# A change to a kernel

A Trainium2 kernel in raw Bass for eight cores. Each change is traced through the code before it is run; then its result is given, and at the end why.

## The inputs

From the reference program:

~~~python
D_MODEL = 1024
BATCH = 8
SEQ = 2048
DEPTH = 1
DEC_BATCH = 128
DEC_SEQ = 4
D_MIX = D_MODEL
MIX_A = D_MIX // 2
A_HEADS = 4
A_DK = MIX_A // A_HEADS
A_DV = MIX_A // A_HEADS
MIX_B = D_MIX - MIX_A
CONV_W = 31
D_IN = 4 * MIX_A + 2 * MIX_B
D_FF = ((8 * D_MODEL + 3 * 256 - 1) // (3 * 256)) * 256
D_PLE = 256
CHUNK = 32
EPS = 1e-6
def setup_inputs(seed: int = 0) -> dict:
    key = jax.random.key(seed)
    ks = jax.random.split(key, 24)
    f32 = jnp.float32
    def nrm(k, shape, scale):
        return jax.random.normal(k, shape, f32) * scale
    return {
        "x_prompt": nrm(ks[0], (BATCH, SEQ, D_MODEL), 1.0),
        "x_sample": nrm(ks[1], (DEC_BATCH, DEC_SEQ, D_MODEL), 1.0),
        "p_prompt": nrm(ks[2], (DEPTH, BATCH, SEQ, D_PLE), 1.0),
        "p_sample": nrm(ks[3], (DEPTH, DEC_BATCH, DEC_SEQ, D_PLE), 1.0),
        "state_hgrn": nrm(ks[4], (DEPTH, DEC_BATCH, A_HEADS, A_DK, A_DV), 0.5),
        "state_conv": nrm(ks[5], (DEPTH, DEC_BATCH, CONV_W - 1, MIX_B), 0.5),
        "norm_mix": 1.0 + nrm(ks[6], (DEPTH, D_MODEL), 0.02),
        "w_in": nrm(ks[7], (DEPTH, D_MODEL, D_IN), D_MODEL ** -0.5),
        "lb_logits": nrm(ks[8], (DEPTH + 1, MIX_A), 0.1),
        "hgrn_out_norm": 1.0 + nrm(ks[9], (DEPTH, A_DV), 0.02),
        "conv_dw": nrm(ks[10], (DEPTH, CONV_W, MIX_B), CONV_W ** -0.5),
        "conv_dw_bias": nrm(ks[11], (DEPTH, MIX_B), 0.02),
        "conv_ln_gain": 1.0 + nrm(ks[12], (DEPTH, MIX_B), 0.02),
        "conv_ln_bias": nrm(ks[13], (DEPTH, MIX_B), 0.02),
        "w_out": nrm(ks[14], (DEPTH, D_MIX, D_MODEL), D_MIX ** -0.5),
        "norm_ffn": 1.0 + nrm(ks[15], (DEPTH, D_MODEL), 0.02),
        "w_ffn_gate": nrm(ks[16], (DEPTH, D_MODEL, D_FF), D_MODEL ** -0.5),
        "w_ffn_up": nrm(ks[17], (DEPTH, D_MODEL, D_FF), D_MODEL ** -0.5),
        "w_ffn_down": nrm(ks[18], (DEPTH, D_FF, D_MODEL), D_FF ** -0.5),
        "norm_ple": 1.0 + nrm(ks[19], (DEPTH, D_MODEL), 0.02),
        "w_ple_gate": nrm(ks[20], (DEPTH, D_MODEL, D_MODEL), D_MODEL ** -0.5),
        "w_ple_proj": nrm(ks[21], (DEPTH, D_PLE, D_MODEL), D_PLE ** -0.5),
        "norm_final": 1.0 + nrm(ks[22], (D_MODEL,), 0.02),
    }
~~~

## The kernel

This version passes the check below. Parts that the changes do not touch are left out, as marked.

~~~python
from contextlib import ExitStack
import numpy as np
import concourse.bass as bass
import concourse.mybir as mybir
from concourse.bass_utils import run_bass_kernel_spmd
F32, BF16 = mybir.dt.float32, mybir.dt.bfloat16
AF = mybir.ActivationFunctionType
ALU = mybir.AluOpType
D = 1024
DFF = 2816
NSEQ = 16
TS = 64
# ... lines 13 to 74 left out
        before, self.tenant[i] = self.tenant[i], gone
# ... lines 76 to 80 left out
def build_once(counts, places, places_t):
# ... lines 82 to 173 left out
    yb = at("yb", 12288, [128, 3, D], F32)
    ybj = at("ybj", 12288, [128, 3, 2 * D], BF16)
    xn3 = [at("xn3_0", 24576, [128, D], BF16), at("xn3_1", 111616, [128, D], BF16)]
    xn3T = at("xn3T", 26624, [128, 2, 8, 128], BF16)
    ptok = at("ptok", 30720, [128, 2, 256], BF16)
    pT = at("pT", 31744, [128, 2, 2, 128], BF16)
    wpg = at("wpgs", 33792, [128, 2, 8, 512], BF16)
    wpp = at("wpps", 99328, [128, 2, D], BF16)
    gfin = at("gfin", 107520, [128, D], F32)
    off = [207104]
    def const_at(name, shape, dt):
        size = int(np.prod(shape[1:])) * (4 if dt == F32 else 2)
        here = at(name, off[0], shape, dt)
        off[0] += (size + 31) // 32 * 32
        assert BASE + off[0] <= 229344, off[0]
        return here
    ident_f = const_at("ident_f", [128, 128], F32)
    ident_b = const_at("ident_b", [128, 128], BF16)
    cmask = const_at("cmask", [128, 128], BF16)
    ones_b = const_at("ones_b", [128, 128], BF16)
    smask = const_at("smask", [64, 16, 4], BF16)
    seqmask = const_at("seqmask", [64, 16], F32)
    smtmp = at("smtmp", HID + 58368, [64, 16, 4], F32)
    vec = const_at("vec", [128, 64], F32)
    cw = const_at("cw", [128, 4, 31], F32)
    lbv = const_at("lbv", [128, 20], F32)
    epsT = const_at("epsT", [128, 1], F32)
    mhalf = const_at("mhalf", [128, 16], F32)
    ss = const_at("ss", [128, 4, NT], F32)
    sso = const_at("sso", [128, 16, 4], F32)
    em = const_at("em", [128, NG, 4, 4], F32)
    elm = const_at("elm", [128, NG, 4, 5], F32)
    gm = const_at("gm", [128, NG, 4, 4], F32)
    B = Banks([es.enter_context(nc.psum_tensor(f"pg{i}", [128, 512], F32)) for i in range(6)], places)
    P = Banks([es.enter_context(nc.psum_tensor(f"pt{i}", [128, 1024], BF16)) for i in range(2)], places_t)
    def rows(i):
        return 64 if i == 16 else 128
    def tok(i):
        return slice(128 * i, 128 * i + rows(i))
    def ksrc(w, c0, n):
        return w.rearrange("(kc p) n -> p kc n", p=128)[:, :, c0:c0 + n]
    def slot_of(j, which):
        return half_slots[which] if j == 5 else slots[2 * (j % 2) + which]
    def per_head(ap):
        return ap.rearrange("p (h t) -> p h t", t=TS)
    def sync(e):
        def load_x(i):
            if i >= 5:
                e.wait_ge(*W("xn1", i - 2))
            e.dma_start(out=xst[:rows(i), i % 2, :], in_=xs if i == 16 else xp[tok(i), :]).then_inc(*Dm("x_in%d" % (i % 2), i))
        def load_h(i):
            if i >= 3:
                e.wait_ge(*W("h1_out%d" % (i % 3), i - 3))
                e.wait_ge(*W("xn2", i - 3))
            e.dma_start(out=hst[:rows(i), i % 3, :], in_=xs if i == 16 else xp[tok(i), :]).then_inc(*Dm("h_in%d" % (i % 3), i))
        def store_h(i):
            e.wait_ge(*W("h1", i, 1))
            e.dma_start(out=h1s[tok(i), :], in_=hst[:rows(i), i % 3, :]).then_inc(*Dm("h1_out%d" % (i % 3), i))
        def store_x2(g, half):
            e.wait_ge(*W("x2st", 4 * g + 2 * half + 1))
            e.dma_start(out=x2s[g, half, :, :], in_=x2st[:].rearrange("p k t -> p (k t)")).then_inc(*Dm("x2_out", g, half))
        for i in range(3):
            e.dma_start(out=hst[:, i, :], in_=xp[tok(i), :]).then_inc(*Dm("h_in%d" % i, i))
        load_x(3)
        e.dma_start(out=vec[:], in_=vecs).then_inc(*Dm("c_vec"))
# ... lines 239 to 244 stand in the diff
                    if s == 0:
                        load_h(4 * g - 1)
                store_x2(g - 1, 0)
                store_x2(g - 1, 1)
# ... lines 249 to 256 stand in the diff
        e.wait_ge(*W("in_ps", 3, "v", 3))
        for g in range(3):
            e.wait_ge(*W("x2_out", g, 1))
            for half in range(2):
                c0 = g * 512 + half * 256
                e.dma_start(out=xn2T[:, :, c0:c0 + 256], in_=x2s[g, half, :, :].rearrange("p (k t) -> p k t", t=256)).then_inc(*Dm("x2_in%d" % g, half))
        e.dma_start(out=scs[:, 0:26, :], in_=sc[:, 4:30, :]).then_inc(*Dm("scs_copy"))
        def load_S0(h):
            if h < 2:
                e.wait_ge(*W("o_ps", 3, 3))
            else:
                e.wait_ge(*W("shs_out%d" % (h % 2), h - 2))
            e.dma_start(out=S0_in[:, h % 2, :, :], in_=sh[:, h, :, :].rearrange("i k v -> k i v")).then_inc(*Dm("S0_in%d" % (h % 2), h))
        def load_hist(g):
            if g < 2:
                e.wait_ge(*W("ct_ps", 15))
            else:
                e.wait_ge(*W("hist_ps", g - 2))
            e.dma_start(out=hist[:120, g % 2, :], in_=sc[4 * g:4 * g + 4, :, :].rearrange("i j c -> (i j) c")).then_inc(*Dm("hist_in%d" % (g % 2), g))
        load_S0(0)
        load_S0(1)
        load_hist(0)
        load_hist(1)
        store_h(12)
        load_h(15)
        store_h(13)
        load_h(16)
        store_h(14)
        store_h(15)
        for h in H4:
            e.wait_ge(*W("Yout", h))
            e.dma_start(out=shp[h], in_=Y[:, h, :]).then_inc(*Dm("shp_out"))
        load_hist(2)
        load_hist(3)
        e.wait_ge(*W("scp_sb"))
        e.dma_start(out=scp, in_=rt_p[:30, :]).then_inc(*Dm("scp_out"))
        e.wait_ge(*W("scs_sb"))
        for i in range(NSEQ):
            e.dma_start(out=scs[i, 26:30, :], in_=rt_s[4 * i:4 * i + 4, :]).then_inc(*Dm("scs_out"))
        for h in H4:
            e.wait_ge(*W("Sn_scaled", h, 3))
            e.dma_start(out=shs[:, h, :, :].rearrange("i k v -> k i v"), in_=S0_in[:, h % 2, :, :]).then_inc(*Dm("shs_out%d" % (h % 2), h))
            if h < 2:
                load_S0(h + 2)
        store_h(16)
        e.wait_ge(*W("ff_ps", LAST_OF[3], 1))
        e.dma_start(out=gfin[:], in_=nfin.partition_broadcast(128)).then_inc(*Dm("gfin"))
        def load_hd(i):
            if i < 4:
                e.wait_ge(*W("ff_ps", NU - 1, 1))
                for s in (range(3) if i == 0 else ()):
                    e.wait_ge(C.of("h1_out%d" % s), C.last("h1_out%d" % s))
            else:
                e.wait_ge(*W("y", i - 4))
            e.dma_start(out=hd[i % 4][:rows(i), :], in_=h1s[tok(i), :]).then_inc(*Dm("hd_in%d" % (i % 4), i))
        for i in range(4):
            load_hd(i)
        for i in range(NT):
            e.wait_ge(*W("y", i))
            e.dma_start(out=ys if i == 16 else yp[tok(i), :], in_=yb[:rows(i), i % 3, :]).then_inc(*Dm("y_out%d" % (i % 3), i))
            if i + 4 < NT:
                load_hd(i + 4)
        for name in ("scp_out", "scs_out", "scs_copy", "shs_out0", "shs_out1", "shp_out", "y_out0", "y_out1", "y_out2"):
            e.wait_ge(C.of(name), C.last(name))
# ... lines 321 to 459 left out
    def pe(e):
# ... lines 461 to 568 left out
        def cat_turn(g, c):
            pk = tbank(("ct", g, c), "cat", g, c)
            e.wait_ge(*W("ctok", g, c, 3))
            for h in H4:
                ins = e.transpose(out=pk[:, 128 * h:128 * h + 128], in_=ctok[:, c, 128 * h:128 * h + 128], identity=ident_b[:])
            ins.then_inc(*N("ct_ps", 4 * g + c))
# ... lines 575 to 671 left out
            bk2 = bank(("ln2S",), "varS")
            e.wait_ge(*W("zbS"))
            e.wait_ge(*W("sqzS"))
            for c in range(4):
                e.matmul(bk1[:, :TS], lhsT=ones_b[:], rhs=zbS[:, c, :], start=(c == 0), stop=(c == 3))
            for c in range(4):
                ins = e.matmul(bk2[:, :TS], lhsT=ones_b[:], rhs=sqzS[:, c, :], start=(c == 0), stop=(c == 3))
            ins.then_inc(*N("lnS_ps"))
            B.drop(("ln1S",))
            B.drop(("ln2S",))
        def samples(k_):
            if k_ == 7:
                k_turn_S()
            if k_ in (8, 9, 10, 11):
                hist_turn(k_ - 8)
            if k_ == 14:
                states_turn()
            if k_ in (8, 12, 16, 20):
                head_S((k_ - 8) // 4)
                states_S((k_ - 8) // 4, (0, 1))
            if k_ in (9, 13, 17, 21):
                states_S((k_ - 8) // 4, (2, 3))
            if k_ == 21:
                ln_S()
            elif k_ == 22:
                norms_S()
            elif k_ == 25:
                out_proj(16)
            elif k_ == 27:
                transposes(16, "x2T", "xn2T")
        e.wait_ge(*W("consts_first"))
        for s in range(4):
            transposes(s, "xT", "xnT")
        for name in IN_ORDER:
            in_block(0, name)
        e.wait_ge(*W("consts_all"))
        for g in range(NG):
            conv(g, 0)
            k_turn(g, 0)
            k_turn(g, 1)
            scores(g, 0)
            scores(g, 1)
            updates(g, 0)
            updates(g, 1)
            conv(g, 1)
            scores(g, 2)
            scores(g, 3)
            updates(g, 2)
            updates(g, 3)
            if g < 3:
                transposes(4 * g + 4, "xT", "xnT")
                transposes(4 * g + 5, "xT", "xnT")
            conv(g, 2)
            for h in H4:
                B.drop(("U", g, h))
            if g < 3:
                transposes(4 * g + 6, "xT", "xnT")
                transposes(4 * g + 7, "xT", "xnT")
            if g == 2:
                transposes(16, "xT", "xnT")
            for c in range(4):
                out_tile(g, c)
            conv(g, 3)
            if g < 3:
# ... lines 736 to 745 stand in the diff
                    out_proj(4 * g + s)
                in_block(g + 1, "cg")
                transposes(4 * g, "x2T", "x2st")
                transposes(4 * g + 1, "x2T", "x2st")
                in_block(g + 1, "ca")
                transposes(4 * g + 2, "x2T", "x2st")
                transposes(4 * g + 3, "x2T", "x2st")
                in_block(g + 1, "v")
        ln_stat(3, 0)
        ln_stat(3, 1)
        unit(0)
        ln_stat(3, 2)
        ln_stat(3, 3)
        unit(1)
        for c in range(4):
            cat_turn(3, c)
        for k_ in (2, 3, 4):
            unit(k_)
        for s in range(4):
            out_proj(12 + s)
        unit(5)
        transposes(12, "x2T", "xn2T")
        transposes(13, "x2T", "xn2T")
        unit(6)
        transposes(14, "x2T", "xn2T")
        transposes(15, "x2T", "xn2T")
        for k_ in range(7, NU):
            samples(k_)
            unit(k_)
        def down(i, half):
            r = rows(i)
            bk = bank(("dn", i, half), "h2", i, half)
            if i == 0 and half == 0:
                for b in range(3):
                    e.wait_ge(*W("w_d%d" % b))
            if half == 0:
                e.wait_ge(*W("hid", max(k_ for k_, (j, c, n) in enumerate(UNITS) if COLS[c][0] < 128 * i + r)))
            for k in range(22):
                ins = e.matmul(bk[:r, :], lhsT=hid[:, k, tok(i)], rhs=wd[:, k, 512 * half:512 * half + 512], start=(k == 0), stop=(k == 21))
            ins.then_inc(*N("dn_ps", i, half))
            B.drop(("dn", i, half))
        def turn3(i):
            r = rows(i)
            pk = tbank(("pT", i), "pT", i)
            e.wait_ge(*W("p_in%d" % (i % 2), i))
            for k in range(2):
                ins = e.transpose(out=pk[:, k * r:(k + 1) * r], in_=ptok[:r, i % 2, 128 * k:128 * k + 128], identity=ident_b[:r, :r])
            ins.then_inc(*N("pT_ps", i))
            pk = tbank(("x3T", i), "xn3T", i)
            e.wait_ge(*W("xn3", i))
            for k in range(8):
                ins = e.transpose(out=pk[:, k * r:(k + 1) * r], in_=xn3[i % 2][:r, 128 * k:128 * k + 128], identity=ident_b[:r, :r])
            ins.then_inc(*N("x3T_ps", i))
        def gates(i):
            r = rows(i)
            for half in range(2):
                bk = bank(("pg", i, half), "sig", i, half)
                if i == 0:
                    e.wait_ge(*W("w_pg%d" % half))
                e.wait_ge(*W("xn3T", i))
                for k in range(8):
                    ins = e.matmul(bk[:r, :], lhsT=xn3T[:, i % 2, k, :r], rhs=wpg[:, half, k, :], start=(k == 0), stop=(k == 7))
                ins.then_inc(*N("pg_ps", i, half))
                B.drop(("pg", i, half))
                bk = bank(("pp", i, half), "prod", i, half)
# ... lines 811 to 827 left out
    def act(e):
# ... lines 829 to 856 left out
        def x_square(i):
            square_sum(0, i, x_tile(i), W(("h_in%d" % i) if i < 3 else ("x_in%d" % (i % 2)), i))
# ... lines 859 to 921 left out
                e.wait_ge(*W("x2_out", g - 1, 1))
            a(X[:, h % 2, :], L[:, h, :], AF.Exp).then_inc(*N("E1", g, h))
            lv = L[:, h, :].rearrange("p (c t) -> p c t", t=128)
            a(elm[:, g, h, 1:5], lv[:, :, 127], AF.Exp)
            a(em[:, g, h, :], em[:, g, h, :], AF.Exp).then_inc(*N("edge", g, h))
            e.wait_ge(*W("edge", g, h))
            a(L[:, h, :], L[:, h, :], AF.Exp, -1.0, lbv[:, 8 + h:9 + h]).then_inc(*N("E2", g, h))
        e.preload_act_table_set(SILU_SET)
        x_square(0)
        x_square(1)
        x_norm(0)
        x_norm(1)
        x_square(2)
        x_norm(2)
        x_square(3)
        x_norm(3)
        e.wait_ge(*W("lb", 0))
        a(lbv[:, 12:16], lbv[:, 12:16], AF.Tanh, 0.5).then_inc(*N("lb_th"))
        e.wait_ge(*W("consts_all"))
        for g in range(NG):
            f_gate(g)
            if g == 3:
                sample_in("f", tS[:], AF.Tanh, 0.5)
            q_act(g)
            if g == 3:
                sample_in("q", qS[:], AF.Silu, 1.0)
            if g:
                for c in range(4):
                    ln_out(g - 1, c)
            og_act(g)
            if g == 3:
                sample_in("og", ogS[:], AF.Silu, 1.0)
            if g:
                i0 = 4 * g - 4
                h_square(i0)
                h_norm(i0)
                h_square(i0 + 1)
                h_norm(i0 + 1)
                h_square(i0 + 2)
                h_square(i0 + 3)
            cg_act(g)
            if g == 3:
                sample_in("cg", zS[:], AF.Tanh, 0.5)
            if g:
                h_norm(i0 + 2)
                h_norm(i0 + 3)
            e.preload_act_table_set(LN_SET)
            if g == 0:
                e.wait_ge(*W("lb", 2))
                a(lbv[:, 8:12], lbv[:, 4:8], AF.Ln).then_inc(*N("lnB"))
                e.wait_ge(*W("lnB"))
            for h in H4:
                e.wait_ge(*W("f", g, h))
                if g:
                    e.wait_ge(*W("out_ps", 4 * g - 1, 1))
                a(L[:, h, :], t[:, h, :], AF.Ln, lbv[:, 4 + h:5 + h], lbv[:, h:h + 1]).then_inc(*N("lf", g, h))
            if g == 3:
                for h in H4:
                    e.wait_ge(*W("fS"))
                    a(LS[:, h, :], tS[:, h, :], AF.Ln, lbv[:, 4 + h:5 + h], lbv[:, h:h + 1]).then_inc(*N("lfS", h))
            if g < 3:
                x_square(4 * g + 4)
                x_square(4 * g + 5)
            for h in H4:
                decays(g, h)
# ... lines 987 to 994 stand in the diff
                e.wait_ge(*W("E1S"))
                for h in H4:
                    a(LS[:, h, :], LS[:, h, :], AF.Exp, -1.0, lbv[:, 8 + h:9 + h]).then_inc(*N("E2S", h))
            for pr in range(2):
                e.wait_ge(*W("kt_ps", g, pr))
                a(ks[:, 2 * pr:2 * pr + 2, 0, :], P.at(("kt", g, pr))[:].rearrange("p (h t) -> p h t", t=512), AF.Copy).then_inc(*N("kt", g, pr))
            conv_out(g, 0)
            for h in (0, 1):
                Sb(g, h, 0)
# ... lines 1004 to 1009 stand in the diff
            for c in (1, 2, 3):
                for h in (2, 3):
                    Sb(g, h, c)
            if g < 3:
                x_norm(4 * g + 6)
                x_norm(4 * g + 7)
            if g == 2:
                x_square(16)
                x_norm(16)
            conv_out(g, 2)
            for c in range(4):
                i = 4 * g + c
                e.wait_ge(*W("o_ps", g, c))
                if i:
                    e.wait_ge(*W("sso", i - 1))
                a(sqo[:], B.at(("o", g, c))[:], AF.Square).then_inc(*N("sqo", i))
            z_square(g, 0)
            z_square(g, 1)
            conv_out(g, 3)
            z_square(g, 2)
            z_square(g, 3)
            e.wait_ge(*W("ln_use", g, 3))
            if g:
                e.wait_ge(*W("z_ln_p", g - 1, 3))
                e.wait_ge(*W("z_ln", g - 1, 1))
            a(lnA[:], B.at(("ln1", g))[:], AF.Square, 1.0 / 512).then_inc(*N("msq", g))
            e.wait_ge(*W("var", g))
            a(lnA[:], lnB[:], AF.Ln, 1.0, epsT[:]).then_inc(*N("rt_ln", g))
            e.wait_ge(*W("rt_ln", g))
            a(lnA[:], lnA[:], AF.Exp, -0.5).then_inc(*N("rs_ln", g))
            e.preload_act_table_set(SILU_SET)
        def unit(k_):
            j, col, n = UNITS[k_]
            c0, cn = COLS[col]
            if k_ == FIRST_OF[2]:
                for name in ("shs_out0", "shs_out1", "scs_out", "scp_out", "shp_out"):
                    e.wait_ge(C.of(name), C.last(name))
                e.wait_ge(*W("xn2T", 16))
                e.wait_ge(*W("zS"))
            e.wait_ge(*W("ff_ps", k_, 0))
            a(hid[:, 4 * j + n, c0:c0 + cn], B.at(("ff", k_, 0))[:, :cn], AF.Silu).then_inc(*N("gs", k_))
        def samples(k_):
            if k_ == 7:
                e.wait_ge(*W("ktS_ps"))
                e.wait_ge(*W("nkS"))
                a(ktokS[:TS, :], P.at(("ktS",))[:TS, 0:512], AF.Copy).then_inc(*N("ktS"))
            if k_ in (7, 11, 15, 19):
                h = (k_ - 7) // 4
                e.wait_ge(*W("S0_in%d" % (h % 2), h))
                if h:
                    e.wait_ge(*W("oS_ps", h - 1))
                a(S0b[:], S0_in[:, h % 2, :, :], AF.Copy).then_inc(*N("S0b", h))
            elif k_ == 20:
                e.wait_ge(*W("zS"))
                e.wait_ge(*W("scS_ps"))
                a(sqzS[:], zS[:], AF.Square).then_inc(*N("sqzS"))
            elif k_ == 21:
                e.wait_ge(*W("lnS_ps"))
                a(ABS[:, 0, :], B.at(("ln1S",))[:, :TS], AF.Square, 1.0 / 512).then_inc(*N("msqS"))
                e.wait_ge(*W("oS", 3))
                a(sqS[:], oS[:], AF.Square).then_inc(*N("sqoS"))
            elif k_ == 23:
                e.preload_act_table_set(LN_SET)
                e.wait_ge(*W("varS"))
                a(ABS[:, 0, :], ABS[:, 1, :], AF.Ln).then_inc(*N("rs_ln_ln"))
# ... lines 1075 to 1145 left out
    def dve(e):
# ... lines 1147 to 1166 left out
                e.wait_ge(*W("x2_out", i // 4, 0))
            turned(i, "x2T", x2st[:, :, 128 * (s % 2):128 * (s % 2) + 128], 8).then_inc(*N("x2st", i))
        def residual(i):
            r = rows(i)
            for half in range(2):
                e.wait_ge(*W("out_ps", i, half))
                e.wait_ge(*W("h_in%d" % (i % 3), i))
                sl = slice(512 * half, 512 * half + 512)
                e.tensor_tensor(out=hst[:r, i % 3, sl], in0=hst[:r, i % 3, sl], in1=B.at(("out", i, half))[:r, :], op=ALU.add).then_inc(*N("h1", i, half))
        def conv_in(g, c):
            e.wait_ge(*W("in_ps", g, "ca", c))
            e.wait_ge(*W("cg", g, c))
            if g:
                e.wait_ge(*W("u_tail", g - 1))
            ca = B.at(("ca", g, c))
            e.scalar_tensor_tensor(out=u[:, c, 30:542], in0=z[:, c, :], scalar=1.0, in1=ca[:], op0=ALU.add, op1=ALU.mult).then_inc(*N("u", g, c))
            C.also(("ca", g, c), "u", g, c)
            if g == 3:
                e.scalar_tensor_tensor(out=cst[:, c, 0:30], in0=z[:, c, 482:512], scalar=1.0, in1=ca[:, 482:512], op0=ALU.add, op1=ALU.mult).then_inc(*N("u_last", c))
                C.also(("ca", g, c), "u_last", c)
        def log_sums(g, h):
            e.wait_ge(*W("lf", g, h))
            e.tensor_tensor_scan(out=L[:, h, :], data0=mask[:], data1=L[:, h, :], initial=0.0, op0=ALU.mult, op1=ALU.add).then_inc(*N("b", g, h))
            lv = L[:, h, :].rearrange("p (c t) -> p c t", t=128)
            e.wait_ge(*W("b", g, h))
            e.tensor_copy(out=em[:, g, h, :], in_=lv[:, :, 63]).then_inc(*N("bm", g, h))
            e.wait_ge(*W("bm", g, h))
            e.tensor_tensor(out=lv, in0=lv, in1=em[:, g, h, :].unsqueeze(2).to_broadcast([128, 4, 128]), op=ALU.subtract).then_inc(*N("bc", g, h))
        def qk_head(g, h):
            e.wait_ge(*W("E1", g, h))
            e.wait_ge(*W("q", g, h))
            if h:
                e.wait_ge(*W("nk", g, h - 1))
            e.tensor_tensor(out=qk[:, h, 0, :], in0=q[:, h, :], in1=X[:, h % 2, :], op=ALU.mult).then_inc(*N("qd", g, h))
            e.wait_ge(*W("E2", g, h))
            e.scalar_tensor_tensor(out=qk[:, h, 1, :], in0=t[:, h, :], scalar=1.0, in1=L[:, h, :], op0=ALU.subtract, op1=ALU.mult).then_inc(*N("nk", g, h))
        def scores_out(g, h):
            e.wait_ge(*W("sc_ps", g, h))
            e.wait_ge(*W("qd", g, 3))
            e.tensor_tensor(out=scm[:, h, :].rearrange("p (c t) -> p c t", t=128), in0=B.at(("sc", g, h))[:].rearrange("p (c t) -> p c t", t=128),
                            in1=cmask[:].unsqueeze(1).to_broadcast([128, 4, 128]), op=ALU.mult).then_inc(*N("scm", g, h))
        def state_step(g, h, c):
            e.wait_ge(*W("U_ps", g, h))
            U = B.at(("U", g, h))[:, 128 * c:128 * c + 128]
            if g == 0 and c == 0:
                e.tensor_scalar(out=Y[:, h, :], in0=U, scalar1=-1.0, scalar2=None, op0=ALU.mult, op1=ALU.bypass).then_inc(*N("Y", g, h, c))
                return
            e.wait_ge(*W("Sb", g, h, c))
            e.wait_ge(*W("gm", g))
            e.wait_ge(*(W("Y", g, h, c - 1) if c else W("Y", g - 1, h, 3)))
            e.scalar_tensor_tensor(out=Y[:, h, :], in0=Y[:, h, :], scalar=gm[:, g, h, c:c + 1], in1=U, op0=ALU.mult, op1=ALU.subtract).then_inc(*N("Y", g, h, c))
        def head_sums(g, c):
            i = 4 * g + c
            e.wait_ge(*W("sqo", i))
            e.tensor_reduce(out=sso[:, i, :], in_=sqo[:].rearrange("p (h v) -> p h v", v=128), axis=mybir.AxisListType.X, op=ALU.add).then_inc(*N("sso", i))
        def head_out(g, c):
            i = 4 * g + c
            e.wait_ge(*W("rso", i))
            e.wait_ge(*W("og", g, c))
            e.wait_ge(*W("o_ps", g, 3))
            for h in H4:
                hs = slice(128 * h, 128 * h + 128)
                e.scalar_tensor_tensor(out=ctok[:, c, hs], in0=B.at(("o", g, c))[:, hs], scalar=sso[:, i, h:h + 1], in1=og[:, c, hs], op0=ALU.mult, op1=ALU.mult).then_inc(*N("ctok", g, c, h))
        def cat_out(g, c):
            e.wait_ge(*W("ct_ps", 4 * g + c))
# ... lines 1232 to 1242 stand in the diff
                e.wait_ge(*W("zb", g, c))
                e.wait_ge(*W("sqz", g, c))
                e.tensor_tensor(out=z[:, c, :], in0=z[:, c, :], in1=lnA[:], op=ALU.mult).then_inc(*N("z_rs_v", g, c))
            for c in (0, 1):
                e.wait_ge(*W("mr", g))
                e.wait_ge(*W("z_rs_v", g, c))
                e.tensor_tensor(out=z[:, c, :], in0=z[:, c, :], in1=lnB[:], op=ALU.subtract).then_inc(*N("z_ln", g, c))
        e.wait_ge(*W("c_vec"))
        e.tensor_tensor(out=lbv[:, 12:16], in0=vec[:, 33:37], in1=vec[:, 37:41], op=ALU.subtract).then_inc(*N("lb", 0))
        for i in range(4):
            x_turned(i)
        e.wait_ge(*W("lb_th"))
        e.tensor_scalar(out=lbv[:, 0:4], in0=lbv[:, 12:16], scalar1=0.25, scalar2=0.75, op0=ALU.mult, op1=ALU.add).then_inc(*N("lb", 1))
        e.tensor_scalar(out=lbv[:, 4:8], in0=lbv[:, 12:16], scalar1=-0.25, scalar2=0.25, op0=ALU.mult, op1=ALU.add).then_inc(*N("lb", 2))
        e.wait_ge(*W("consts_all"))
        for g in range(NG):
            if g:
                for s in range(4):
                    residual(4 * g - 4 + s)
                x2_turned(4 * g - 4)
                x2_turned(4 * g - 3)
            for c in range(4):
                conv_in(g, c)
            if g:
                x2_turned(4 * g - 2)
                x2_turned(4 * g - 1)
            if g == 3:
                e.wait_ge(*W("inS_ps", "ca"))
                e.wait_ge(*W("cgS"))
                e.scalar_tensor_tensor(out=cstS[:], in0=zS[:], scalar=1.0, in1=per_head(B.at(("ca", "S"))[:, 0:4 * TS]), op0=ALU.add, op1=ALU.mult).then_inc(*N("cstS"))
                C.also(("caS",), "cstS")
            for h in H4:
                log_sums(g, h)
            for s in range(4):
                e.wait_ge(*W("in_ps", g, "v", s))
                if g:
                    e.wait_ge(*W("o_ps", g - 1, 3))
                e.tensor_copy(out=V[:, s, :], in_=B.at(("v", g, s))[:]).then_inc(*N("v", g, s))
            if g == 3:
                e.wait_ge(*W("inS_ps", "v"))
                e.tensor_copy(out=VS[:TS, :], in_=B.at(("v", "S"))[:TS, :]).then_inc(*N("vS"))
                e.wait_ge(*W("cstS"))
                e.tensor_scalar(out=ufs[:, :, :, 30:34], in0=cstS[:].rearrange("p c (i t) -> p c i t", t=4), scalar1=0.5, scalar2=None, op0=ALU.mult, op1=ALU.bypass).then_inc(*N("ufs_new"))
                lv = LS[:].rearrange("p h (i t) -> p (h i) t", t=4)
                e.wait_ge(*W("lfS", 3))
                for j in range(3):
                    if j:
                        e.wait_ge(*W("bS", j - 1))
                    e.tensor_tensor(out=lv[:, :, j + 1], in0=lv[:, :, j + 1], in1=lv[:, :, j], op=ALU.add).then_inc(*N("bS", j))
            for h in H4:
                qk_head(g, h)
            e.wait_ge(*W("edge", g, 3))
            if g:
                e.wait_ge(*W("elm0", g))
            e.tensor_tensor(out=gm[:, g, :, :], in0=em[:, g, :, :], in1=elm[:, g, :, 0:4], op=ALU.mult).then_inc(*N("gm", g))
            scores_out(g, 0)
            scores_out(g, 1)
            for c in range(4):
                state_step(g, 0, c)
                state_step(g, 1, c)
            scores_out(g, 2)
            scores_out(g, 3)
            if g < 3:
                x_turned(4 * g + 4)
                x_turned(4 * g + 5)
            for c in range(4):
                state_step(g, 2, c)
                state_step(g, 3, c)
            if g < 3:
                x_turned(4 * g + 6)
                x_turned(4 * g + 7)
            if g == 2:
                x_turned(16)
            if g == 3:
                e.wait_ge(*W("E1S"))
                e.wait_ge(*W("qS"))
                e.tensor_tensor(out=qdS[:], in0=qS[:], in1=XS[:], op=ALU.mult).then_inc(*N("qdS"))
                e.wait_ge(*W("E2S", 3))
                e.scalar_tensor_tensor(out=nkS[:], in0=tS[:], scalar=1.0, in1=LS[:], op0=ALU.subtract, op1=ALU.mult).then_inc(*N("nkS"))
                for h in H4:
                    e.wait_ge(*W("Y", g, h, 3))
                    e.tensor_scalar(out=Y[:, h, :], in0=Y[:, h, :], scalar1=elm[:, g, h, 4:5], scalar2=None, op0=ALU.mult, op1=ALU.bypass).then_inc(*N("Yout", h))
            for c in range(4):
                head_sums(g, c)
# ... lines 1327 to 1335 stand in the diff
            e.wait_ge(*W("ff_ps", k_, 1))
            e.wait_ge(*W("gs", k_))
            h_ = hid[:, 4 * j + n, c0:c0 + cn]
            e.tensor_tensor(out=h_, in0=h_, in1=B.at(("ff", k_, 1))[:, :cn], op=ALU.mult).then_inc(*N("hid", k_))
        def hist_out(g):
            e.wait_ge(*W("hist_ps", g))
            e.tensor_copy(out=ufs[:, :, 4 * g:4 * g + 4, 0:30], in_=B.at(("hist", g))[:, 0:480].rearrange("p (c i j) -> p c i j", c=4, j=30)).then_inc(*N("ufs", g))
        def conv_sample(c, js):
            for j in js:
                if c == 0 and j == 0:
                    e.wait_ge(*W("ufs", 3))
                    e.wait_ge(*W("ufs_new"))
                    e.wait_ge(*W("z_act", 3, 3))
                if c:
                    e.wait_ge(*W("zS_sum", c - 1))
                e.tensor_tensor(out=ctmp[:, :, j, :], in0=ufs[:, c, :, j:j + 31], in1=cw[:, c, :].unsqueeze(1).to_broadcast([128, NSEQ, 31]), op=ALU.mult).then_inc(*N("ctmp", c, j))
            if js[-1] < 3:
                return
            e.wait_ge(*W("ctmp", c, 3))
            if c == 0:
                e.wait_ge(*W("cstS"))
            e.tensor_reduce(out=zS[:, c, :], in_=ctmp[:].rearrange("p i t j -> p (i t) j"), axis=mybir.AxisListType.X, op=ALU.add).then_inc(*N("zS_sum", c))
        def states_S(h):
            if h:
                e.wait_ge(*W("Sn_ps", h - 1, 3))
            else:
                e.wait_ge(*W("ctok", 3, 3, 3))
            e.tensor_tensor(out=vm[:TS, :, :], in0=VS[:TS, 128 * h:128 * h + 128].unsqueeze(1).to_broadcast([TS, NSEQ, 128]),
                            in1=seqmask[:].unsqueeze(2).to_broadcast([TS, NSEQ, 128]), op=ALU.mult).then_inc(*N("vm", h))
        def states_out(h, bs):
            for b in bs:
                e.wait_ge(*W("Sn_ps", h, b))
                e.wait_ge(*W("S0b", h))
                si = S0_in[:, h % 2, 4 * b:4 * b + 4, :]
                e.scalar_tensor_tensor(out=si, in0=B.at(("Sn", h, b))[:].rearrange("p (i v) -> p i v", v=128), scalar=-1.0, in1=si, op0=ALU.mult, op1=ALU.add).then_inc(*N("Sn", h, b))
        def samples(k_):
            if k_ == 7:
                e.wait_ge(*W("scS_ps"))
                e.tensor_tensor(out=scmS[:TS, :, :], in0=B.at(("scS",))[:TS, 0:4 * TS].rearrange("p (h t) -> p h t", t=TS),
                                in1=smask[:].rearrange("p i t -> p (i t)").unsqueeze(1).to_broadcast([TS, 4, TS]), op=ALU.mult).then_inc(*N("scmS"))
            if k_ in (8, 9, 10, 11):
                hist_out(k_ - 8)
            if k_ in (7, 11, 15, 19):
                states_S((k_ - 7) // 4)
            if k_ in (8, 12, 16, 20):
                h = (k_ - 8) // 4
                e.wait_ge(*W("oS_ps", h))
                e.tensor_copy(out=oS[:, h, :], in_=B.at(("oS", h))[:, 0:TS]).then_inc(*N("oS", h))
                states_out(h, (0, 1))
            if k_ in (9, 13, 17, 21):
                states_out((k_ - 8) // 4, (2, 3))
            if k_ in (12, 14, 16, 18):
                conv_sample((k_ - 12) // 2, (0, 1))
            elif k_ in (13, 15, 17, 19):
                conv_sample((k_ - 12) // 2, (2, 3))
            if k_ == 14:
                e.wait_ge(*W("st_ps", 0))
                e.tensor_scalar(out=rt_p[:30, :], in0=B.at(("scp",))[:30, :], scalar1=0.5, scalar2=None, op0=ALU.mult, op1=ALU.bypass).then_inc(*N("scp_sb"))
                e.wait_ge(*W("st_ps", 1))
                e.tensor_scalar(out=rt_s[:TS, :], in0=B.at(("scs",))[:TS, :], scalar1=0.5, scalar2=None, op0=ALU.mult, op1=ALU.bypass).then_inc(*N("scs_sb"))
            elif k_ == 19:
                e.wait_ge(*W("zS_sum", 3))
                e.tensor_tensor(out=zS[:], in0=zS[:], in1=vec[:, 41:45].unsqueeze(2).to_broadcast([128, 4, TS]), op=ALU.add).then_inc(*N("zS"))
            elif k_ == 22:
                e.wait_ge(*W("soS_ps"))
                e.wait_ge(*W("st_ps", 1))
                e.tensor_scalar(out=rsoS[:], in0=per_head(B.at(("soS",))[:, 0:4 * TS]), scalar1=1.0 / 128, scalar2=EPS, op0=ALU.mult, op1=ALU.add).then_inc(*N("sso_S"))
            elif k_ == 21:
                e.wait_ge(*W("msqS"))
                e.scalar_tensor_tensor(out=ABS[:, 1, :], in0=B.at(("ln2S",))[:, :TS], scalar=1.0 / 512, in1=ABS[:, 0, :], op0=ALU.mult, op1=ALU.subtract).then_inc(*N("var0S"))
                e.wait_ge(*W("var0S"))
                e.tensor_scalar(out=ABS[:, 1, :], in0=ABS[:, 1, :], scalar1=EPS, scalar2=None, op0=ALU.add, op1=ALU.bypass).then_inc(*N("varS"))
                e.tensor_scalar(out=muS[:], in0=B.at(("ln1S",))[:, :TS], scalar1=1.0 / 512, scalar2=None, op0=ALU.mult, op1=ALU.bypass).then_inc(*N("muS"))
            elif k_ == 23:
                e.wait_ge(*W("rs_lnS"))
                e.wait_ge(*W("muS"))
                e.tensor_tensor(out=ABS[:, 1, :], in0=muS[:], in1=ABS[:, 0, :], op=ALU.mult).then_inc(*N("mrS"))
                e.wait_ge(*W("sqzS"))
                e.tensor_tensor(out=zS[:], in0=zS[:], in1=ABS[:, 0, :].unsqueeze(1).to_broadcast([128, 4, TS]), op=ALU.mult).then_inc(*N("z_rsS"))
                e.wait_ge(*W("mrS"))
                e.wait_ge(*W("z_rsS"))
                e.tensor_tensor(out=zS[:], in0=zS[:], in1=ABS[:, 1, :].unsqueeze(1).to_broadcast([128, 4, TS]), op=ALU.subtract).then_inc(*N("z_lnS"))
                e.wait_ge(*W("rso_S"))
                e.wait_ge(*W("sqoS"))
                e.tensor_tensor(out=oS[:], in0=oS[:], in1=rsoS[:], op=ALU.mult).then_inc(*N("o_rsS"))
                e.wait_ge(*W("o_rsS"))
                e.scalar_tensor_tensor(out=catS[:, 0:4, :], in0=oS[:], scalar=vec[:, 32:33], in1=ogS[:], op0=ALU.mult, op1=ALU.mult).then_inc(*N("catS", 3))
            elif k_ == 25:
# ... lines 1424 to 1429 stand in the diff
        for c in range(4):
            cat_out(3, c)
        for k_ in (2, 3, 4):
            unit(k_)
        for s in range(4):
            residual(12 + s)
        unit(5)
        x2_turned(12)
        x2_turned(13)
        unit(6)
        x2_turned(14)
        x2_turned(15)
        for k_ in range(7, NU):
            samples(k_)
            unit(k_)
        def h2(i, half):
            r = rows(i)
            e.wait_ge(*W("dn_ps", i, half))
            e.wait_ge(*W("hd_in%d" % (i % 4), i))
            sl = slice(512 * half, 512 * half + 512)
            e.tensor_tensor(out=hd[i % 4][:r, sl], in0=hd[i % 4][:r, sl], in1=B.at(("dn", i, half))[:r, :], op=ALU.add).then_inc(*N("h2", i, half))
        def x3_turned(i):
            r = rows(i)
            e.wait_ge(*W("x3T_ps", i))
            if i >= 2:
                e.wait_ge(*W("pg_ps", i - 2, 1))
            e.tensor_tensor(out=xn3T[:, i % 2, :, :r], in0=P.at(("x3T", i))[:, 0:8 * r].rearrange("p (k t) -> p k t", t=r),
                            in1=vec[:, 16:24].unsqueeze(2).to_broadcast([128, 8, r]), op=ALU.mult).then_inc(*N("xn3T", i))
        def gated(i):
            r = rows(i)
            for half in range(2):
                sl = slice(512 * half, 512 * half + 512)
                e.wait_ge(*W("pp_ps", i, half))
                e.wait_ge(*W("sig", i, half))
                e.tensor_tensor(out=yb[:r, i % 3, sl], in0=yb[:r, i % 3, sl], in1=B.at(("pp", i, half))[:r, :], op=ALU.mult).then_inc(*N("prod", i, half))
        def h3(i):
            r = rows(i)
            e.wait_ge(*W("prod", i, 1))
            e.wait_ge(*W("xn3", i))
            e.tensor_tensor(out=hd[i % 4][:r, :], in0=hd[i % 4][:r, :], in1=yb[:r, i % 3, :], op=ALU.add).then_inc(*N("h3", i))
        def out_y(i):
            r = rows(i)
            e.wait_ge(*W("h3", i))
            e.wait_ge(*W("rs3", i))
            if i == 0:
                e.wait_ge(*W("gfin"))
            e.scalar_tensor_tensor(out=yb[:r, i % 3, :], in0=hd[i % 4][:r, :], scalar=ss[:r, 3, i:i + 1], in1=gfin[:r, :], op0=ALU.mult, op1=ALU.mult).then_inc(*N("y", i))
        for i in range(NT):
            h2(i, 0)
            if i >= 2:
                gated(i - 2)
                h3(i - 2)
            h2(i, 1)
            if i:
                x3_turned(i - 1)
            if i >= 2:
                out_y(i - 2)
        gated(15)
        x3_turned(16)
        h3(15)
        out_y(15)
        gated(16)
        h3(16)
        out_y(16)
    block = es.enter_context(nc.Block())
# ... lines 1495 to 1553 left out
~~~

## The check

Each version is built for the chip and then run in the instruction-level simulator with its race detector on. The run must end, and the outputs must be finite and agree with the reference within bounds. A version can fail by a data race, a semaphore race, a deadlock, NaN or inf, wrong values, a read of memory that it has not written, or a refusal by the build. The simulator fills memory that was never written with NaN and refuses most reads of bytes that still belong to an earlier tile. The race detector takes semaphore waits and drains, with what follows from them, as order. Queue order serves between TensorE's matmuls and transposes, except in the row-tile case below; on another engine it does not order a compute instruction's write after an earlier compute instruction's read, whatever the distance. It also counts as data races, when nothing orders them, two engines on one PSUM bank and 32-partition quadrant, reads included; two matmuls from different row tiles of one tiling mode into one bank and quadrant; and two Pool instructions in which different Q7 cores both read or both write the same 16 partitions, the cores being counted from each operand's start partition. A wait on an engine's compute instruction covers its earlier compute instructions. Most reads of SBUF or PSUM bytes last written under another tensor's name are refused, padding included.

## Change 1, to the kernel above

~~~diff
--- before.py
+++ after.py
@@ -239,6 +239,9 @@
         e.dma_start(out=cw[:].rearrange("p c j -> p (c j)"), in_=convw).then_inc(*Dm("c_cw"))
         e.wait_ge(*W("w_ca"))
         for g in range(NG):
+            if g < 3:
+                load_x(4 * g + 4)
+                load_x(4 * g + 5)
             if g:
                 for s in range(4):
                     store_h(4 * g - 4 + s)
@@ -249,8 +252,8 @@
             for s in (range(3) if g else ()):
                 load_h(4 * g + s)
             if g < 3:
-                for s in range(4):
-                    load_x(4 * g + 4 + s)
+                load_x(4 * g + 6)
+                load_x(4 * g + 7)
             if g == 2:
                 load_x(16)
         e.wait_ge(*W("inS_ps", "v"))
@@ -736,10 +739,10 @@
                 for c in range(4):
                     ln_stat(g, c)
                     in_chunk(g + 1, "f", c)
+                for c in range(4):
+                    cat_turn(g, c)
                 if g == 2:
                     in_sample("f")
-                for c in range(4):
-                    cat_turn(g, c)
                 in_block(g + 1, "q")
                 in_block(g + 1, "og")
                 for s in range(4):
@@ -987,8 +990,6 @@
             if g < 3:
                 x_norm(4 * g + 4)
                 x_norm(4 * g + 5)
-                x_square(4 * g + 6)
-                x_square(4 * g + 7)
             else:
                 e.wait_ge(*W("bS", 2))
                 a(XS[:], LS[:], AF.Exp).then_inc(*N("E1S"))
@@ -1004,6 +1005,9 @@
             for c in (1, 2, 3):
                 for h in (0, 1):
                     Sb(g, h, c)
+            if g < 3:
+                x_square(4 * g + 6)
+                x_square(4 * g + 7)
             conv_out(g, 1)
             for h in (2, 3):
                 Sb(g, h, 0)
@@ -1232,11 +1236,12 @@
             e.wait_ge(*W("nk", g, 3))
             e.tensor_scalar(out=cat[:, :, 0, 128 * c:128 * c + 128], in0=P.at(("ct", g, c))[:, 0:512].rearrange("p (h t) -> p h t", t=128),
                             scalar1=vec[:, 32:33], scalar2=None, op0=ALU.mult, op1=ALU.bypass).then_inc(*N("cat", g, c))
-        def layer_norm(g):
+        def variance(g):
             e.wait_ge(*W("msq", g))
             if g:
                 e.wait_ge(*W("z_ln_p", g - 1, 3))
             e.scalar_tensor_tensor(out=lnB[:], in0=B.at(("ln2", g))[:], scalar=1.0 / 512, in1=lnA[:], op0=ALU.mult, op1=ALU.subtract).then_inc(*N("var", g))
+        def layer_norm(g):
             e.wait_ge(*W("rs_ln", g))
             e.scalar_tensor_tensor(out=lnB[:], in0=B.at(("ln1", g))[:], scalar=1.0 / 512, in1=lnA[:], op0=ALU.mult, op1=ALU.mult).then_inc(*N("mr", g))
             for c in (0, 1):
@@ -1327,9 +1332,10 @@
             for c in range(4):
                 head_out(g, c)
             if g < 3:
-                layer_norm(g)
+                variance(g)
                 for c in range(4):
                     cat_out(g, c)
+                layer_norm(g)
         def unit(k_):
             j, col, n = UNITS[k_]
             c0, cn = COLS[col]
@@ -1424,6 +1430,7 @@
                 residual(16)
             elif k_ == 27:
                 x2_turned(16)
+        variance(3)
         layer_norm(3)
         unit(0)
         unit(1)
~~~

### Trace

1. Hunks in order.
 - Sync: `load_x(4g+4)` and `load_x(4g+5)` move to the top of each trip; 4g+6 and 4g+7 stay below. Touches `xst` and `x_in0/1`.
 - PE, g == 2: `in_sample("f")` moves behind the four `cat_turn`s. Touches banks of B and P.
 - Act: `x_square(4g+6)` and `x_square(4g+7)` move behind the `Sb` of heads 0 and 1.
 - DVE: `layer_norm` is split into `variance` (`var`) and the rest (`mr`, `z_rs_v`, `z_ln`).
 - DVE, g < 3: `variance`, four `cat_out`, `layer_norm`.
 - DVE, g = 3: `variance(3)` directly before `layer_norm(3)`.

2. Can the early loads overwrite a live `xst` slot? Slot is i % 2, and the load has `e.wait_ge(*W("xn1", i - 2))` from i = 5. In trip 0 no store precedes, so the order 4, 5, 6, 7 is as before. Load 4 takes slot 0, not used by tiles 0 to 2, which sit in `hst`; 5 waits for xn1 of 3. In trip 1, 8 and 9 wait for xn1 of 6 and 7; 10 and 11 wait for 8 and 9. In trip 2, 12 waits for xn1 of 10, and 16 for 14. Each wait names the slot's last reader. One DMA per slot is in flight, so `x_in0` and `x_in1` cannot be met by a mixed count.

3. Can Sync now block with needed stores behind it? At the top of trip 1 it waits for xn1 of 7, issued by Act in its trip 0. Act reaches that without `store_h(0)` or `store_x2(0, ...)`: the `x2_out` wait in `decays` is for g - 1. Loads 6 and 7, which it does need, were issued in Sync's trip 0. At trip 2 the wait is for xn1 of 11, in Act's trip 1; that trip needs `x2_out` of group 0, already issued in Sync's trip 1. No printed cycle. Trip 3 adds no load.

4. Do the later squares starve anything printed? In trip 0 Act now does `x_norm(4)`, `x_norm(5)`, E1 to kt work, `conv_out(0)`, Sb of heads 0 and 1, then squares 6 and 7. Those Sb depend through `Y` on `U_ps` of heads 0 and 1. PE issues their updates before `transposes(4)`, and tiles 6 and 7 come after `conv(g, 2)`. `x_norm(6)` stays after Sb of heads 2 and 3, so square still precedes norm. The order among x squares is unchanged, hence their counts too. The engine that turns the sums into a root, and its position in its queue, are in lines left out; no printed line shows it ahead of work that these Sb need.

5. Is the split norm still ordered? Act writes `lnA` and signals `msq`; `variance` waits and writes `lnB`, signalling `var`. Act waits `var`, reads `lnB`, rewrites `lnA` as `rt_ln` then `rs_ln`. `layer_norm` waits `rs_ln` before `mr` overwrites `lnB`; that closes both the read by Act and the earlier write by DVE. The reuse at g + 1 is held by `z_ln_p` of c = 3 and by Act's wait for `z_ln` of c = 1 before `msq`.

6. Can cat work in front of `mr` deadlock? `cat_out(g, 0)` needs `ct_ps`, so PE must reach `cat_turn` while the `ln1` bank is unread by `mr`. After the last `ln_stat`, PE issues only f chunk 3 first. The demand is `ln1`, `ln2` and f 0 to 3, six banks for the six of B; o banks are freed by `head_out`, earlier on DVE. The seventh, `in_sample("f")` at g = 2, would be the risk, and it now stands behind the turns. Exact placement in `Banks` is left out. P has two banks: `cat_turn(g, 2)` waits for `cat` of c = 0, which needs `variance`, `msq` and `ln_use`, all from PE work already issued. No cycle appears.

7. Does `cat_out` now hit live bytes? It writes `cat[:, :, 0, ...]` with its wait for `nk` of head 3, and reads neither `z` nor `lnB`. The norm writes only `z` and `lnB`. The later `z_ln` delays `ln_out(g, c)`, which Act runs in trip g + 1 after f and q; PE's q blocks do not need it, and `out_proj` stands after them.

8. At g = 3, `variance(3)` and `layer_norm(3)` emit the old sequence.

9. The riskiest access is `mr`'s late read of `ln1`, closed by `in_sample("f")` now following `cat_turn`. The unseen queue that roots the squares and the unseen bank placement keep some doubt. The forecast is a pass.

Verdict before the run: it passes the check (chance of passing: 77 in 100).

### Result

The version passed the check.

## Why change 1 passed

A near version deadlocked:

~~~text
DeadlockException: Deadlock detected!
simulate(): machine quiescent with 5 timeline(s) still parked — deadlock:
  Core 0: DVE waits for PE, PE waits for DVE.
  Core 0: DVE is stuck at I-2714 (EventSemaphore, just before kernel.py:1237): s_ct_ps (Sem125) is 8 and must be >= 9. PE I-6607 (Matmult, kernel.py:576) would add 1, but comes 38 instructions after I-6569, where PE is stuck; 7 more instructions would add to it.
  Core 0: PE is stuck at I-6569 (EventSemaphore, just before kernel.py:508): s_mr (Sem212) is 2 and must be >= 3. DVE I-2727 (TensorScalarPtr, kernel.py:1246) would add 1, but comes 13 instructions after I-2714, where DVE is stuck; 1 more instruction would add to it.
[cut]
~~~

From that version to this one:

~~~diff
--- before.py
+++ after.py
@@ -740,8 +740,8 @@
                     ln_stat(g, c)
                     in_chunk(g + 1, "f", c)
+                for c in range(4):
+                    cat_turn(g, c)
                 if g == 2:
                     in_sample("f")
-                for c in range(4):
-                    cat_turn(g, c)
                 in_block(g + 1, "q")
                 in_block(g + 1, "og")
~~~

The version holds because PE reaches the four `cat_turn(g, c)` before `in_sample("f")` at g = 2. The change moves `cat_out` ahead of `layer_norm` on DVE, so `mr`, the last DVE reader of the `ln1` bank, now stands behind four waits `e.wait_ge(*W("ct_ps", 4 * g + c))`. Anything that PE issues before `cat_turn` and that needs `mr` therefore closes a cycle.

The near version has `in_sample("f")` first. Its message shows both halves. DVE waits for `s_ct_ps` >= 9 with 8 reached, which is `cat_turn(2, 0)`; PE waits for `s_mr` >= 3 with 2 reached, which is `mr` of group 2. PE's missing increment, I-6607, lies 38 instructions behind I-6569, and DVE's, I-2727, lies 13 behind I-2714. The wait at I-6569 belongs to `in_sample("f")`: the place of that call against the turns is all that differs, and moving it removes the deadlock. That the wait is the call's bank claim is a reading, since the bank code is not printed. `ln1`, `ln2` and four f chunks ask for six banks, as many as `B` has, so the sample block is a seventh claim.

The deciding rule comes from the code and the message: each queue runs in order, and a wait may not stand before the work that lets the other queue meet it. In the kernel before the change, `layer_norm(g)` ran before `cat_out`, so the old PE order was safe there.

On a chip. No chip run of this version is shown, and a pass in the simulator leaves that open.

The trace in hindsight. Step 6 decided it: six banks of `B` taken, `in_sample("f")` the seventh, and that call now behind the turns. The near run shows that this call waits for `mr` of group 2.

Step 4 is false in "`x_norm(4)`, `x_norm(5)`, E1 to kt work": E1 is issued in `decays(g, h)`, which precedes `x_norm(4)`; only the two kt copies stand between `x_norm(5)` and `conv_out(0)`. The conclusion stands.

Steps 4 and 6 rested on left-out lines: the engine that roots the squares, bank placement, and the release by `cat`. The pass settles that none of these deadlocks.

To carry over. When work that frees a PSUM bank is moved behind a wait on another engine, check that this engine claims no bank depending on that release before it issues what the wait needs; the trip with an extra block, here g = 2, is the one to count.
